# A change to a kernel

A Trainium2 kernel in raw Bass. Each change is traced through the code before it is run; then its result is given, and at the end why.

## The inputs

From the reference program:

~~~python
D_MODEL = 1024
BATCH = 1
SEQ = 1024
DEPTH = 1
N_HEADS = 8
HEAD_DIM = 64
ATTN_WIDTH = N_HEADS * HEAD_DIM
IDX_HEADS = 8
IDX_DIM = 64
IDX_SCALE = (IDX_HEADS ** -0.5) * (IDX_DIM ** -0.5)
TOPK_MAX = 256
Q_BLOCK = 128
POOL_WINDOWS = (2, 4, 8, 16)
POOL_GROUPS = len(POOL_WINDOWS)
POOL_WIDTH = 512
POOL_GROUP_WIDTH = POOL_WIDTH // POOL_GROUPS
N_BRANCHES = 2
D_FF = -(-8 * D_MODEL // (3 * 256)) * 256
RMS_EPS = 1e-6
NEG_BIG = -1e30
IN_COLS = (ATTN_WIDTH, HEAD_DIM, HEAD_DIM, IDX_HEADS * IDX_DIM, IDX_DIM, IDX_HEADS,
           POOL_WIDTH, N_BRANCHES * D_MODEL)
D_IN = int(sum(IN_COLS))
IN_SPLITS = [int(c) for c in np.cumsum(IN_COLS)[:-1]]
kernel_name = "hybrid_dsa_pool_gated_block"
_drawn_inputs = setup_inputs
def setup_inputs(seed: int = 0) -> dict:
    key = jax.random.key(seed)
    ks = jax.random.split(key, 16)
    f32 = jnp.float32
    def w(k, shape, fan_in):
        return jax.random.normal(k, shape, f32) * (fan_in ** -0.5)
    def gain(k, shape):
        return 1.0 + 0.02 * jax.random.normal(k, shape, f32)
    L = DEPTH
    return {
        "x": jax.random.normal(ks[0], (BATCH, SEQ, D_MODEL), f32),
        "norm_mix": gain(ks[1], (L, D_MODEL)),
        "w_in": w(ks[2], (L, D_MODEL, D_IN), D_MODEL),
        "q_norm": gain(ks[3], (L, HEAD_DIM)),
        "k_norm": gain(ks[4], (L, HEAD_DIM)),
        "w_pool_group": w(ks[5], (L, POOL_GROUPS, POOL_GROUP_WIDTH, POOL_GROUP_WIDTH), POOL_GROUP_WIDTH),
        "pool_scale": gain(ks[6], (L, POOL_WIDTH)),
        "w_branch_attn": w(ks[7], (L, ATTN_WIDTH, D_MODEL), ATTN_WIDTH),
        "w_branch_pool": w(ks[8], (L, POOL_WIDTH, D_MODEL), POOL_WIDTH),
        "w_out": w(ks[9], (L, D_MODEL, D_MODEL), D_MODEL),
        "norm_ffn": gain(ks[10], (L, D_MODEL)),
        "w_ffn_gate": w(ks[11], (L, D_MODEL, D_FF), D_MODEL),
        "w_ffn_up": w(ks[12], (L, D_MODEL, D_FF), D_MODEL),
        "w_ffn_down": w(ks[13], (L, D_FF, D_MODEL), D_FF),
    }
def setup_inputs(seed=0):
    import zlib
    import numpy as np
    out = dict(_drawn_inputs(seed))
    spreads = {}
    factors = {'q_norm': 8.0, 'k_norm': 8.0, 'pool_scale': 5.833, 'norm_ffn': 4.348}
    for name, (base, spread) in spreads.items():
        noise = np.random.default_rng([zlib.crc32(name.encode()), seed]).standard_normal(out[name].shape)
        drawn = base * np.exp(spread * noise) if base else spread * noise
        out[name] = __import__('jax').numpy.asarray(drawn.astype(out[name].dtype))
    for name, factor in factors.items():
        out[name] = (out[name] * factor).astype(out[name].dtype)
    return out
~~~

## The kernel

This version passes the check below. Parts that the changes do not touch are left out, as marked.

~~~python
from contextlib import ExitStack
import concourse.bass as bass
from concourse import mybir
F32 = mybir.dt.float32
F32R = mybir.dt.float32r
F16 = mybir.dt.float16
I32 = mybir.dt.int32
U8 = mybir.dt.uint8
ALU = mybir.AluOpType
ACT = mybir.ActivationFunctionType
AX = mybir.AxisListType
P = 128
HALF = 512
SLOT = 1024
# ... lines 15 to 21 left out
    def __init__(self, products, at, i=0, step=0):
        self.slot = at % 2
        self.n = at + step * i
        self.turn = at // 2 + (step // 2) * i
        self.first = at < 2 and step == 0
        self.freed = None if self.first else products[at - 1] + step * i
def hybrid_block(nc, x, norm_mix, w_in, q_norm, k_norm, w_pool_group, pool_scale, w_branch_attn,
                 w_branch_pool, w_out, norm_ffn, w_ffn_gate, w_ffn_up, w_ffn_down, out):
    _, S, D = x.shape
    HD = q_norm.shape[1]
    AW = w_branch_attn.shape[1]
    NH = AW // HD
    PW = w_branch_pool.shape[1]
    G = PW // P
    F = w_ffn_gate.shape[2]
    IH = (w_in.shape[2] - AW - 2 * HD - HD - PW - 2 * D) // (HD + 1)
    NT, KD, KA, KP, NF = S // P, D // P, AW // P, PW // P, F // P
# ... lines 39 to 46 left out
    C_U = C_KI + HD + IH
    C_GA = C_U + PW
    C_GP = C_GA + D
    w_in0 = w_in[0].rearrange("(c p) n -> p c n", p=P)
    w_bp = w_branch_pool[0].rearrange("(c p) n -> p c n", p=P)
    w_ba = w_branch_attn[0].rearrange("(c p) n -> p c n", p=P)
    w_o = w_out[0].rearrange("(c p) n -> p c n", p=P)
    w_g = w_ffn_gate[0].rearrange("(c p) n -> p c n", p=P)
    w_u = w_ffn_up[0].rearrange("(c p) n -> p c n", p=P)
    w_d = w_ffn_down[0].rearrange("(c p) n -> p c n", p=P)
    plan = []
    for b in range(IH // 2):
        plan.append(("qi", b, w_in0[:, :, C_QI + b * P:C_QI + (b + 1) * P], 2))
# ... lines 60 to 83 stand in the diff
    N_QI = PRODUCTS[at["kv", 0]]
    QI_ORDER = [(0, 0), (1, 0), (0, 1), (1, 1), (2, 0), (2, 1), (3, 0), (3, 1)]
    FIRST_SUM = [sum(k + 2 for k in range(g)) + 1 for g in range(G)]
    PRODUCTS[1] = 3
    def product(kind, k, part=0):
        return PRODUCTS[at[kind, k]] + part + 1
    def pooled_in(g):
        return g % 2
    def block(n, i=0, step=0):
        return Block(PRODUCTS, n, i, step)
    ATT = [(t, h) for t in range(NT) for h in range(NH)]
    QH = range(T0, NT)
    IDX = [(t, h) for t in QH for h in range(IH)]
    PIECE = 2
    slots = []
    tied = {}
    def pieces(kind):
        return (KP if kind == "bp" else KD) // PIECE
    for n in range(at["kv", 0], at["ba", 0]):
        kind, k = plan[n][:2]
        per = pieces(kind)
        for q in range(2 * per):
            if kind in ("kv", "q") and q % per == per - 1:
                tied.setdefault(len(slots) + 2, []).append(("turn", kind, k, q // per))
# ... lines 108 to 118 stand in the diff
    IDX_PER_SLOT = 2
    idx = att = turned = prepped = 0
    TOP_BIT = 30
    search = [("sign",)] + [("bit", b) for b in range(TOP_BIT, -1, -1)] + [("select", t) for t in QH]
    found = 0
    s = 0
    while s < n_stream or att < len(ATT) + 3 or turned < NT:
# ... lines 126 to 129 left out
        side.extend(tied.get(s, []))
        for _ in range(IDX_PER_SLOT):
# ... lines 132 to 134 left out
            side.append(("idx", idx))
            us_pe += 2 * (t + 1) * P / 2400
            us_dve = max(us_dve, us_pe) + (t + 1) * P / 960 + 0.1
# ... lines 138 to 148 stand in the diff
            if ready and (us_dve < us_pe + 2 or s >= n_stream):
                if h == 0 and t < T0:
                    side.append(("dist", t))
                    us_dve += 0.2
                if h == 2 and t:
                    side.append(("attend", t - 1))
# ... lines 155 to 179 left out
    with ExitStack() as ctx:
        def sem(name):
            return ctx.enter_context(nc.semaphore(name))
        BASE = (nc.sbuf_base + 63) // 64 * 64
        KB = 1024
        A_CONST = BASE
        A_G = A_CONST + 512 + 2 * KB
        A_STAGE = A_G + 4 * KB
        A_R2 = A_STAGE + 24 * KB
        A_R1 = A_R2 + 64 * KB
        A_SC = A_R1 + 40 * KB
# ... lines 191 to 202 left out
        def sb(name, shape, dt, offset):
            return nc.alloc_sbuf_tensor_at(name, shape, dt, offset=offset)
# ... lines 205 to 210 left out
        gain = sb("gain", [P, D], F32, A_G)
# ... lines 212 to 225 left out
        KW = HD + IH
# ... lines 227 to 256 left out
        a_hi = sb("a_hi", [P, KA, S], F32R, A_R2)
        a_lo = sb("a_lo", [P, KA, S], F32R, A_R2 + 16 * KB)
        k_hi = sb("k_hi", [P, S], F32R, A_R1 + 32 * KB)
        k_lo = sb("k_lo", [P, S], F32R, A_R1 + 36 * KB)
        g_attn = sb("g_attn", [P, KD, S], F32, A_R2 + 32 * KB)
        m_pool = sb("m_pool", [P, KD, S], F32, A_R1)
        m_f = sb("m_f", [P, 2, S], F32, A_R1 + 32 * KB)
# ... lines 264 to 277 stand in the diff
        rs = tiny("rs", NT)
        minus_half = tiny("minus_half", NT)
        w_idx = tiny("w_idx", NT * IH)
        edge = tiny("edge", G * PAD)
# ... lines 282 to 298 left out
        ps = ctx.enter_context(nc.psum_tensor("ps", [P, 8, HALF], F32))
        ga_dram = nc.dram_tensor("ga_scratch", [P, KD, S], F32, kind="Internal").ap()
        mp_dram = nc.dram_tensor("mp_scratch", [P, KD, S], F32, kind="Internal").ap()
        x2_dram = nc.dram_tensor("x2_scratch", [P, NT, D], F32, kind="Internal").ap()
        def pair(b):
            return ps[:, b:b + 2, :].rearrange("p b n -> p (b n)")
        raw_landed = [sem("raw_landed0"), sem("raw_landed1")]
        hi_done, lo_done, products = sem("hi_done"), sem("lo_done"), sem("products")
# ... lines 307 to 327 left out
        ga_stored = [sem("ga_stored0"), sem("ga_stored1")]
# ... lines 329 to 332 left out
        pen_done, dist_done, bias_done = sem("pen_done"), sem("dist_done"), sem("bias_done")
        qk_done, lg_done, nm_done, ex_done = sem("qk_done"), sem("lg_done"), sem("nm_done"), sem("ex_done")
        tp_done, pt_done, pv_done = sem("tp_done"), sem("pt_done"), sem("pv_done")
# ... lines 336 to 349 stand in the diff
        def dist_tile(t):
            return score_tile(t) if t >= T0 else dist01[:, t * P:(2 * t + 1) * P]
        def wait_evac(eng, kind, k, half):
            eng.wait_ge(evac, product(kind, k, half) - N_QI)
        def load(sp, b, src):
            if not b.first:
                sp.wait_ge(hi_done, b.n - 1)
                sp.wait_ge(lo_done, b.n - 1)
            c, n = src.shape[1], src.shape[2]
            dst = raw[:, b.slot, 0:c * n].rearrange("p (c n) -> p c n", c=c)
            sp.dma_start(dst, src).then_inc(raw_landed[b.slot], 16)
        def load_gate_up(sp, i):
            for b in range(2):
                for k, w in enumerate((w_g, w_u)):
                    f = 2 * i + b
                    cols = slice(f * P, (f + 1) * P) if isinstance(f, int) else bass.ds(f * P, P)
# ... lines 366 to 371 stand in the diff
            else:
                eng.wait_ge(products, PRODUCTS[N_DN] + m)
        @engines.sync
        def _(sp):
            for t in range(NT):
                if t >= 4:
                    sp.wait_ge(xn_done, t - 3)
                    sp.wait_ge(sq_done, t - 3)
                sp.dma_start(x_in[:, t % 4, :], x[0, t * P:(t + 1) * P, :]).then_inc(x_landed[t % 4], 16)
                if t == 0:
                    sp.dma_start(gain[:], norm_mix.broadcast_to([P, D])).then_inc(consts_in, 16)
# ... lines 383 to 388 stand in the diff
                load_gate_up(sp, i)
            for j in range(2):
                cols = slice(j * HALF, (j + 1) * HALF)
                load(sp, block(N_DN + j * DR), w_d[:, 0:2, cols])
                with sp.Fori(0, (DR - 1) // 2) as i:
                    for b in range(2):
# ... lines 395 to 402 stand in the diff
        @engines.gpsimd
        def _(pool):
            state = {"n": 0}
            def split_lo(b, width=SLOT):
                pool.wait_ge(hi_done, b.n + 1)
                pool.wait_ge(raw_landed[b.slot], 16 * (b.turn + 1))
                if not b.first:
                    pool.wait_ge(products, b.freed)
                pool.tensor_tensor(w_lo[:, b.slot, :width], raw[:, b.slot, :width],
                                   w_hi[:, b.slot, :width].bitcast(F32), ALU.subtract).then_inc(lo_done, 1)
            def lo_until(n):
                while state["n"] < n:
                    k = state["n"]
                    src = plan[k][2] if k < N_UP else None
                    split_lo(block(k), src.shape[1] * src.shape[2] if src is not None else SLOT)
                    state["n"] += 1
# ... lines 419 to 427 left out
            def rstd(k, n, sums, means, out_, ready, m_done, r_done, count):
                pool.wait_ge(ready, k)
                pool.tensor_scalar(means, sums, 1.0 / count, RMS_EPS, ALU.mult, ALU.add).then_inc(m_done, 1)
# ... lines 431 to 445 left out
            for n, q, side in slots:
# ... lines 447 to 454 left out
                for what, *arg in side:
# ... lines 456 to 459 left out
                    elif what == "window":
# ... lines 461 to 479 left out
                        pool.tensor_tensor(src[:, PAD:2 * PAD], src[:, PAD:2 * PAD], edge[:, g * PAD:(g + 1) * PAD],
                                           ALU.mult).then_inc(win_done, 1)
# ... lines 482 to 493 left out
                    elif what == "mix":
# ... lines 495 to 498 left out
                        cols = slice(half * HALF, (half + 1) * HALF)
# ... lines 500 to 509 left out
            lo_until(at["ba", 0] + 2)
            for j in range(KD):
                if j % 2:
                    lo_until(at["ba", j // 2] + 3)
# ... lines 514 to 524 stand in the diff
        @engines.scalar
        def _(act):
            state = {"n": 0}
            def split_hi(b, width=SLOT):
                act.wait_ge(raw_landed[b.slot], 16 * (b.turn + 1))
                if not b.first:
                    act.wait_ge(products, b.freed)
                    act.wait_ge(lo_done, b.n - 1)
                act.activation(w_hi[:, b.slot, :width], raw[:, b.slot, :width], ACT.Copy).then_inc(hi_done, 1)
            def hi_until(n):
                while state["n"] < n:
                    k = state["n"]
                    src = plan[k][2] if k < N_UP else None
                    split_hi(block(k), src.shape[1] * src.shape[2] if src is not None else SLOT)
                    state["n"] += 1
            act.dma_start(kw_raw[:], w_in0[:, :, C_KI:C_KI + KW]).then_inc(kw_in, 16)
# ... lines 541 to 546 left out
            def indexer_keys(half):
                act.wait_ge(ki_done, half + 1)
                cols = slice(half * HALF, (half + 1) * HALF)
                for o in range(2):
                    act.activation(ki_hi[o * HD:(o + 1) * HD, cols], ps[0:HD, 2 + half, :], ACT.Copy).then_inc(kih_done, 1)
                act.activation(wi_t[HD:KW, cols], ps[HD:KW, 2 + half, :], ACT.Copy, scale=IDX_SCALE).then_inc(wit_done, 1)
            def indexer_queries(u):
                act.wait_ge(products, u + 1)
                b, half = QI_ORDER[u]
                cols = slice(half * HALF, (half + 1) * HALF)
                act.activation(qi[0:HD, 2 * b, cols], ps[0:HD, u % 2, :], ACT.Copy).then_inc(qih_done, 1)
                act.activation(qi[HD:P, 2 * b + 1, cols], ps[HD:P, u % 2, :], ACT.Copy).then_inc(qih_done, 1)
# ... lines 559 to 612 left out
            def probs_out(i):
# ... lines 614 to 618 left out
                act.activation(probs_t[:, i % 2, :W], pair(4)[:, :W], ACT.Copy).then_inc(pt_done, 1)
            def stream_out(kind, k, half):
                multiplied(act, kind, k, half)
                src = ps[:, half, :]
                cols = slice(half * HALF, (half + 1) * HALF)
# ... lines 624 to 628 left out
                elif kind == "u":
# ... lines 630 to 636 left out
                    act.activation(u_raw[:, k % 2, cols], src, ACT.Copy).then_inc(u_copied, 1)
                    act.activation(u_pad[:, PAD + half * HALF:PAD + (half + 1) * HALF], src, ACT.Copy,
                                   scale=1.0 / POOL_WINDOWS[k]).then_inc(evac, 1)
                elif kind == "gp":
# ... lines 641 to 655 stand in the diff
                    act.dma_start(ga_dram[:, k, cols], gate[:, half, :]).then_inc(ga_stored[half], 16)
# ... lines 657 to 663 stand in the diff
                                          bp[:, half, :]).then_inc(mp_stored[half], 16)
                    if kind == "gp" and q == 0 and k:
                        for half in range(2):
                            act.wait_ge(mp_done, 2 * (k - 1) + half + 1)
                            act.dma_start(mp_dram[:, k - 1, half * HALF:(half + 1) * HALF],
                                          bp[:, half, :]).then_inc(mp_stored[half], 16)
                    if q == 0:
                        hi_until(n + 2)
# ... lines 672 to 683 stand in the diff
                for what, *arg in side:
                    if what == "turn":
                        kind, k, half = arg
                        u = 2 * (k + 1) + half if kind == "q" else half
                        act.wait_ge(turned_up, u + 1)
                        dst = (kv_nat[:, 4 * half:4 * half + 4, :] if kind == "kv" else
                               q_nat[:, 4 * half:4 * half + 4, k * P:(k + 1) * P])
                        act.activation(dst, ps[:, 6, :].rearrange("p (t n) -> p t n", t=4), ACT.Copy).then_inc(nat_done, 1)
                    elif what == "idx":
# ... lines 693 to 698 left out
                        act.activation(relu[:, i % 3, :W], pair(2 + 2 * (i % 2))[:, :W], ACT.Relu).then_inc(relu_done, 1)
# ... lines 700 to 705 left out
                    elif what == "mix":
# ... lines 707 to 711 left out
                        act.activation(pt_f[:], ps[:, 7, :], ACT.Copy, scale=psc[:, g:g + 1]).then_inc(ptf_done, 1)
                        act.activation(pt_hi[:, g, half * HALF:(half + 1) * HALF], ps[:, 7, :], ACT.Copy,
                                       scale=psc[:, g:g + 1]).then_inc(pth_done, 1)
                    elif what == "knorm":
                        act.wait_ge(nat_done, 2)
                        act.wait_ge(ptl_done, 2 * G)
                        act.wait_ge(pm_done, 2 * G)
                        act.wait_ge(pll_done, G)
# ... lines 720 to 741 left out
            act.dma_start(gain[:], norm_ffn.broadcast_to([P, D])).then_inc(gain2_in, 16)
            hi_until(at["ba", 0] + 2)
            for j in range(KD):
                if j % 2:
                    hi_until(at["ba", j // 2] + 3)
# ... lines 747 to 799 stand in the diff
                    for b in range(2):
                        step(base + 1 + b + 2 * i, 2 + 2 * b + 4 * i, block(N_DN + base + 2 + b, i, 2))
                if j == 0:
                    step(DR, 0, block(N_DN + DR + 1))
            step(2 * DR - 2, NF - 4, block(N_ALL - 1))
            step(2 * DR - 1, NF - 2, None)
        @engines.tensor
        def _(pe):
            def three(dst, s_hi, s_lo, m_hi_, m_lo_, first, last):
                nc.tensor.matmul(dst, s_hi, m_hi_, start=first, stop=False)
                nc.tensor.matmul(dst, s_hi, m_lo_, start=False, stop=False)
                return nc.tensor.matmul(dst, s_lo, m_hi_, start=False, stop=last)
            def ready(b):
                pe.wait_ge(hi_done, b.n + 1)
                pe.wait_ge(lo_done, b.n + 1)
            def views(b, chunks):
                return (w_hi[:, b.slot, :].rearrange("p (c n) -> p c n", c=chunks),
                        w_lo[:, b.slot, :].rearrange("p (c n) -> p c n", c=chunks))
            def by_half(b, half, bank, hi, lo, chunks=None, width=KD):
                wh, wl = (a[:, b.slot, 0:width * P].rearrange("p (c n) -> p c n", c=width) for a in (w_hi, w_lo))
                cols = slice(half * HALF, (half + 1) * HALF)
                for c in chunks if chunks is not None else range(width):
                    last = three(ps[:, bank, :], wh[:, c, :], wl[:, c, :], hi[:, c, cols], lo[:, c, cols],
                                 c == 0, c == width - 1)
                return last
            def by_column(b, bank, hi, lo):
                for half in range(2):
                    last = by_half(b, half, bank + half, hi, lo)
                return last
            def by_branch(b, bank, k, hi, lo):
                wh, wl = views(b, KA)
                for half in range(2):
                    cols = slice(half * HALF, (half + 1) * HALF)
                    for c in range(KA):
                        last = three(ps[:, bank + half, :], wh[:, c, k * P:(k + 1) * P], wl[:, c, k * P:(k + 1) * P],
                                     hi[:, c, cols], lo[:, c, cols], c == 0, c == KA - 1)
                return last
            def turn(t, src, bank):
                for c in range(KD):
                    last = nc.tensor.transpose(pair(bank)[:, c * P:(c + 1) * P], src[:, c * P:(c + 1) * P], ident[:])
                return last
# ... lines 841 to 928 left out
            for n, q, side in slots:
# ... lines 930 to 948 left out
                for what, *arg in side:
# ... lines 950 to 989 left out
                    elif what == "kturn":
# ... lines 991 to 993 left out
                        for c in range(4):
                            last = nc.tensor.transpose(ps[:, 7, c * P:(c + 1) * P],
                                                       kn[:, 4 * half + c, :, :].rearrange("p a d -> p (a d)"), ident[:])
                        last.then_inc(kt_done, 1)
                    elif what == "qturn":
# ... lines 999 to 1001 left out
                        for c in range(KA):
                            last = nc.tensor.transpose(ps[:, 7, c * P:(c + 1) * P], q_s[:, c * P:(c + 1) * P], ident[:])
                        last.then_inc(qt_done, 1)
# ... lines 1005 to 1012 left out
                    elif what == "aturn":
# ... lines 1014 to 1016 left out
                        for c in range(KA):
                            last = nc.tensor.transpose(ps[:, 7, c * P:(c + 1) * P], q_nat[:, t, c * P:(c + 1) * P],
                                                       ident[:])
                        last.then_inc(at_done, 1)
            pe.wait_ge(evac, PRODUCTS[at["ba", 0]] - N_QI)
            pe.wait_ge(al_done, NT)
            pe.wait_ge(ah_done, NT)
            for j in range(KD):
                b = block(at["ba", j // 2])
                ready(b)
# ... lines 1027 to 1090 stand in the diff
                return nc.vector.tensor_tensor(dst, a, b, ALU.subtract)
            for g, w in enumerate(POOL_WINDOWS):
                for k in range(PAD):
# ... lines 1094 to 1097 left out
            minus(kw_lo[:], kw_raw[:], kw_hi[:].bitcast(F32)).then_inc(kwl_done, 1)
            def indexer_keys(half):
                cols = slice(half * HALF, (half + 1) * HALF)
                dve.wait_ge(kih_done, 2 * half + 2)
                dve.wait_ge(wit_done, half + 1)
                for o in range(2):
                    minus(ki_lo[o * HD:(o + 1) * HD, cols], ps[0:HD, 2 + half, :],
                          ki_hi[0:HD, cols].bitcast(F32)).then_inc(kil_done, 1)
            def indexer_queries(u):
                b, half = QI_ORDER[u]
                cols = slice(half * HALF, (half + 1) * HALF)
                dve.wait_ge(qih_done, 2 * u + 1)
                minus(qi[HD:P, 2 * b, cols], ps[0:HD, u % 2, :], qi[0:HD, 2 * b, cols].bitcast(F32)).then_inc(qil_done, 1)
                dve.wait_ge(qih_done, 2 * u + 2)
                minus(qi[0:HD, 2 * b + 1, cols], ps[HD:P, u % 2, :],
                      qi[HD:P, 2 * b + 1, cols].bitcast(F32)).then_inc(qil_done, 1)
            dve.wait_ge(consts_in, 16 * 6)
            for t in range(NT + 1):
                if t < NT:
# ... lines 1117 to 1120 left out
                    nc.vector.scalar_tensor_tensor(xn[:, t % 2, :], x_in[:, t % 4, :], rs[:, t:t + 1], gain[:],
                                                   ALU.mult, ALU.mult).then_inc(xn_done, 1)
# ... lines 1123 to 1237 left out
            for n, q, side in slots:
                for what, *arg in side:
# ... lines 1240 to 1277 left out
                    elif what == "qturn":
                        t = arg[0]
                        for o in range(2):
                            dve.wait_ge(qh_done, 2 * t + o + 1)
                            rows, other = slice(o * HD, (o + 1) * HD), slice((1 - o) * HD, (2 - o) * HD)
                            nc.vector.scalar_tensor_tensor(q_st[other, t % 2, o::2, :],
                                                           ps[rows, 7, :].rearrange("p (c n) -> p c n", c=NH // 2),
                                                           gq[rows, :], q_st[rows, t % 2, o::2, :].bitcast(F32),
                                                           ALU.mult, ALU.subtract).then_inc(ql_done, 1)
# ... lines 1287 to 1290 left out
                    elif what == "attend":
# ... lines 1292 to 1296 left out
                        nc.vector.tensor_tensor(q_nat[:, t, :].rearrange("p (h d) -> p h d", h=NH),
                                                ps[:, 6, :].rearrange("p (h d) -> p h d", h=NH),
                                                row_inv[:].unsqueeze(2).broadcast_to([P, NH, HD]),
                                                ALU.mult).then_inc(an_done, 1)
# ... lines 1301 to 1306 left out
            dve.wait_ge(mp_loaded, 16)
            for j in range(KD):
                multiplied(dve, "ba", j // 2, j % 2)
                dve.wait_ge(ga_loaded[j], 16)
                if j >= 2:
                    dve.wait_ge(ml_done, j - 1)
# ... lines 1313 to 1339 stand in the diff
                for b in range(2):
                    f = 2 * i + b
# ... lines 1342 to 1348 stand in the diff
            def act_lo(m, f, s, first=False):
                dve.wait_ge(ach_done, 2 * m + s + 1)
                if not first:
                    slot_free(dve, m, s)
# ... lines 1353 to 1359 stand in the diff
                with dve.Fori(0, (NF - 2) // 2) as i:
                    for b in range(2):
                        act_lo(j * DR + 1 + i, 2 + 2 * i + b, b)
                if j == 0:
# ... lines 1364 to 1371 stand in the diff
                                            ALU.add).then_inc(y_done, 1)
_INS = ["x", "norm_mix", "w_in", "q_norm", "k_norm", "w_pool_group", "pool_scale", "w_branch_attn",
        "w_branch_pool", "w_out", "norm_ffn", "w_ffn_gate", "w_ffn_up", "w_ffn_down"]
_OUTS = [((1, 1024, 1024), "float32")]
def kernel(**inputs):
# ... lines 1377 to 1382 left out
    for name in _INS:
        a = _np.ascontiguousarray(inputs[name])
        arrays[f"in_{name}_dram"] = a
        args.append(nc.dram_tensor(f"in_{name}_dram", a.shape, _mybir.dt.from_np(a.dtype), kind="ExternalInput").ap())
    for i, (shape, dtype) in enumerate(_OUTS):
        dt = _mybir.dt.from_np(_np.dtype(dtype))
        args.append(nc.dram_tensor(f"out_{i}_dram", shape, dt, kind="ExternalOutput").ap())
# ... lines 1390 to 1393 left out
~~~

## The check

Each version is built for the chip and then run in the instruction-level simulator with its race detector on. The run must end, and the outputs must be finite and agree with the reference within bounds. A version can fail by a data race, a semaphore race, a deadlock, NaN or inf, wrong values, a read of memory that it has not written, or a refusal by the build. The simulator fills memory that was never written with NaN and refuses most reads of bytes that still belong to an earlier tile.

## Change 1, to the kernel above

~~~diff
--- before.py
+++ after.py
@@ -60,24 +60,30 @@
     plan.append(("kv", 0, w_in0[:, :, C_KV:C_KV + 2 * HD], 2))
     for c in range(KA):
         plan.append(("q", c, w_in0[:, :, C_Q + c * P:C_Q + (c + 1) * P], 2))
+    def gate_attn(j):
+        plan.append(("ga", j, w_in0[:, :, C_GA + j * P:C_GA + (j + 1) * P], 2))
+    EARLY_GA = G + 1
     for g in range(G):
         plan.append(("u", g, w_in0[:, :, C_U + g * P:C_U + (g + 1) * P], 2))
-    plan.append(("ga", 0, w_in0[:, :, C_GA:C_GA + P], 2))
+        gate_attn(g)
+    gate_attn(G)
     for j in range(KD):
         plan.append(("gp", j, w_in0[:, :, C_GP + j * P:C_GP + (j + 1) * P], 2))
         plan.append(("bp", j, w_bp[:, :, j * P:(j + 1) * P], 2))
-    for j in range(1, KD):
-        plan.append(("ga", j, w_in0[:, :, C_GA + j * P:C_GA + (j + 1) * P], 2))
+    for j in range(EARLY_GA, KD):
+        gate_attn(j)
     for jj in range(KD // 2):
         plan.append(("ba", jj, w_ba[:, :, jj * 2 * P:(jj + 1) * 2 * P], 2))
-    for j in range(2):
+    QUARTERS = [(half, j) for half in range(2) for j in range(2)]
+    for g, (half, j) in enumerate(QUARTERS):
         for m in range(KD // 2):
-            plan.append(("wo", 4 * j + m, w_o[:, 2 * m:2 * m + 2, j * HALF:(j + 1) * HALF], 1))
+            plan.append(("wo", KD // 2 * g + m, w_o[:, 2 * m:2 * m + 2, j * HALF:(j + 1) * HALF], 1))
     at = {(kind, k): n for n, (kind, k, _, _) in enumerate(plan)}
     N_UP = len(plan)
     N_DN = N_UP + 2 * NF
     DR = NF // 2
     N_ALL = N_DN + 2 * DR
+    DOWN_TILES = [(t + NT // 2) % NT for t in range(NT)]
     PRODUCTS = [0]
     for n in range(N_ALL):
         PRODUCTS.append(PRODUCTS[-1] + (plan[n][3] if n < N_UP else 1))
@@ -108,11 +114,12 @@
             if kind == "u" and q == 2 * per - 1:
                 e = len(slots)
                 tied.setdefault(e + 2, []).append(("window", k))
-                tied.setdefault(e + 10, []).insert(0, ("pooled", k))
-                tied.setdefault(e + 12, []).append(("mix", k, 0))
-                tied.setdefault(e + 14, []).append(("mix", k, 1))
+                late = 10 + 2 * k
+                tied.setdefault(e + late, []).insert(0, ("pooled", k))
+                tied.setdefault(e + late + 2, []).append(("mix", k, 0))
+                tied.setdefault(e + late + 4, []).append(("mix", k, 1))
                 if k == G - 1:
-                    start_att = e + 18
+                    start_att = e + late + 7
             slots.append((n, q, []))
     n_stream = len(slots)
     us_pe = us_dve = 0.0
@@ -138,11 +145,11 @@
             idx += 1
         if s == start_att:
             side += [("knorm",), ("qnorm", 0)]
-        if s == start_att + 2:
+        if s == start_att + 5:
             side += [("kturn", 0), ("qscale", 0)]
-        if s == start_att + 4:
+        if s == start_att + 7:
             side += [("kturn", 1), ("qturn", 0)]
-        if s > start_att + 5 and att < len(ATT) + 3:
+        if s > start_att + 9 and att < len(ATT) + 3:
             i = att
             t, h = ATT[i] if i < len(ATT) else (NT, i - len(ATT))
             ready = t < T0 or t == NT or found >= TOP_BIT + 3 + t - T0
@@ -264,14 +271,14 @@
         m_hi = sb("m_hi", [P, KD, S], F32R, A_SC)
         m_lo = sb("m_lo", [P, KD, S], F32R, A_SC + 32 * KB)
         x2 = sb("x2", [P, NT, D], F32, A_R2)
-        xn2 = sb("xn2", [P, 2, D], F32, A_R1)
+        xn2 = sb("xn2", [P, 2, D], F32, A_R1 + 24 * KB)
         h2_hi = sb("h2_hi", [P, KD, S], F32R, A_SC)
         h2_lo = sb("h2_lo", [P, KD, S], F32R, A_SC + 32 * KB)
         act_t = sb("act_t", [P, NF, S], F32, A_R2)
         silu = sb("silu", [P, 2, S], F32, A_R2 + 88 * KB)
         x2b = sb("x2b", [P, NT, D], F32, A_SC)
-        ac_hi = sb("ac_hi", [P, 2, S], F32R, A_SC + 32 * KB)
-        ac_lo = sb("ac_lo", [P, 2, S], F32R, A_SC + 40 * KB)
+        ac_hi = sb("ac_hi", [P, 2, S], F32R, A_R2 + 96 * KB)
+        ac_lo = sb("ac_lo", [P, 2, S], F32R, A_SC + 64 * KB)
         y = sb("y", [P, NT, HALF], F32, A_SC + 48 * KB)
         ssq = tiny("ssq", NT)
         ms = tiny("ms", NT)
@@ -336,14 +343,15 @@
         ri_done, an_done, at_done, ah_done, al_done = (sem("ri_done"), sem("an_done"), sem("at_done"),
                                                        sem("ah_done"), sem("al_done"))
         ga_loaded = [sem(f"ga_loaded{j}") for j in range(KD)]
-        mp_loaded, x_loaded, gain2_in = sem("mp_loaded"), sem("x_loaded"), sem("gain2_in")
+        x_loaded = [sem("x_loaded0"), sem("x_loaded1")]
+        mp_loaded, gain2_in = sem("mp_loaded"), sem("gain2_in")
         mg_done, mf_done, mh_done, ml_done = sem("mg_done"), sem("mf_done"), sem("mh_done"), sem("ml_done")
         x2_done, x2_stored, x2_loaded = sem("x2_done"), sem("x2_stored"), sem("x2_loaded")
         sq2_done, ms2_done, rs2_done = sem("sq2_done"), sem("ms2_done"), sem("rs2_done")
         xn2_done, tr2_done, xh2_done, xl2_done = sem("xn2_done"), sem("tr2_done"), sem("xh2_done"), sem("xl2_done")
         silu_done, act_done = sem("silu_done"), sem("act_done")
         ach_done, acl_done, ac_used = sem("ach_done"), sem("acl_done"), sem("ac_used")
-        y_done, y_stored = sem("y_done"), sem("y_stored")
+        summed, y_done, y_stored = sem("summed"), sem("y_done"), sem("y_stored")
         engines = ctx.enter_context(nc.Block())
         def score_tile(t):
             return scores[:, SC_AT[t]:SC_AT[t] + (t + 1) * P]
@@ -366,6 +374,8 @@
                     load(sp, block(N_UP + 2 * b + k, i, 4), w[:, :, cols])
         def multiplied(eng, kind, k, part=0):
             eng.wait_ge(products, product(kind, k, part))
+        def turned_x2(t):
+            return pair((4 if t < NT // 2 else 0) + 2 * (t % 2))
         def slot_free(eng, m, s):
             if s == 0:
                 eng.wait_ge(ac_used, m)
@@ -383,6 +393,12 @@
                 if t in (3, 4):
                     load(sp, block(t - 3), plan[t - 3][2])
             for n in range(2, N_UP):
+                if n == at["ba", 2]:
+                    sp.wait_ge(products, PRODUCTS[at["ba", 0]])
+                    for half in range(2):
+                        sp.wait_ge(ga_stored[half], 16 * KD)
+                    for j in range(KD):
+                        sp.dma_start(g_attn[:, j, :], ga_dram[:, j, :]).then_inc(ga_loaded[j], 16)
                 load(sp, block(n), plan[n][2])
             load_gate_up(sp, 0)
             with sp.Fori(1, NF // 2) as i:
@@ -395,8 +411,8 @@
                         load(sp, block(N_DN + j * DR + 1 + b, i, 2),
                              w_d[:, bass.ds(2 + 2 * b + 4 * i, 2), cols])
             for j in range(2):
-                for t in range(NT):
-                    sp.wait_ge(y_done, j * NT + t + 1)
+                for k, t in enumerate(DOWN_TILES):
+                    sp.wait_ge(y_done, j * NT + k + 1)
                     sp.dma_start(out[0, t * P:(t + 1) * P, j * HALF:(j + 1) * HALF],
                                  y[:, t, :]).then_inc(y_stored, 16)
             sp.wait_ge(y_stored, 16 * 2 * NT)
@@ -514,11 +530,11 @@
                 pool.wait_ge(mh_done, j + 1)
                 pool.tensor_tensor(m_lo[:, j, :], m_f[:, j % 2, :], m_hi[:, j, :].bitcast(F32),
                                    ALU.subtract).then_inc(ml_done, 1)
-            lo_until(N_UP)
+            first_wo = at["wo", 0]
+            lo_until(first_wo + KD + 2)
             for t in range(NT):
                 rstd(t + 1, 1, ssq[:, t:t + 1], ms[:, t:t + 1], rs[:, t:t + 1], sq2_done, ms2_done, rs2_done, D)
-            split_lo(block(N_UP))
-            split_lo(block(N_UP + 1))
+                lo_until({1: first_wo + KD + 3, 3: N_UP + 1, 5: N_UP + 2}.get(t, 0))
             with pool.Fori(0, (N_ALL - N_UP - 2) // 2) as i:
                 split_lo(block(N_UP + 2, i, 2))
                 split_lo(block(N_UP + 3, i, 2))
@@ -641,15 +657,16 @@
                     if k:
                         act.wait_ge(mp_done, 2 * (k - 1) + half + 1)
                     else:
-                        act.wait_ge(ga_stored[half], 16)
+                        act.wait_ge(ga_stored[half], 16 * EARLY_GA)
                     act.activation(gate[:, half, :], src, ACT.Sigmoid).then_inc(evac, 1)
                 elif kind == "bp":
                     if k:
                         act.wait_ge(mp_stored[half], 16 * k)
                     act.activation(bp[:, half, :], src, ACT.Copy).then_inc(evac, 1)
                 elif kind == "ga":
-                    if k >= 1:
+                    if k >= EARLY_GA:
                         act.wait_ge(mp_done, 2 * KD - 1 + half)
+                    if k:
                         act.wait_ge(ga_stored[half], 16 * k)
                     act.activation(gate[:, half, :], src, ACT.Sigmoid).then_inc(evac, 1)
                     wait_evac(act, "ga", k, half)
@@ -657,7 +674,7 @@
             for n, q, side in slots:
                 if n is not None:
                     kind, k = plan[n][:2]
-                    if kind == "ga" and q == 0 and k == 1:
+                    if kind == "ga" and q == 0 and k == EARLY_GA:
                         for half in range(2):
                             act.wait_ge(mp_done, 2 * (KD - 1) + half + 1)
                             act.dma_start(mp_dram[:, KD - 1, half * HALF:(half + 1) * HALF],
@@ -672,12 +689,7 @@
                     half, piece = divmod(q, pieces(kind))
                     if piece == pieces(kind) - 1:
                         stream_out(kind, k, half)
-                    if n == at["ba", 0] - 1 and q == 2 * pieces(kind) - 1:
-                        for half in range(2):
-                            act.wait_ge(ga_stored[half], 16 * KD)
-                        for j in range(KD):
-                            act.dma_start(g_attn[:, j, :], ga_dram[:, j, :]).then_inc(ga_loaded[j], 16)
-                    if n == at["ga", 2] and q == 0:
+                    if n == at["ga", EARLY_GA + 1] and q == 0:
                         for half in range(2):
                             act.wait_ge(mp_stored[half], 16 * KD)
                         act.dma_start(m_pool[:], mp_dram).then_inc(mp_loaded, 16)
@@ -747,53 +759,64 @@
                 act.wait_ge(mf_done, j + 1)
                 act.activation(m_hi[:, j, :], m_f[:, j % 2, :], ACT.Copy).then_inc(mh_done, 1)
             act.wait_ge(mf_done, KD)
-            act.dma_start(x2[:], x[0].rearrange("(t p) d -> p t d", p=P)).then_inc(x_loaded, 16)
-            hi_until(N_UP)
-            for t in range(NT + 1):
-                if t < NT:
-                    act.wait_ge(x2_done, NT + t + 1)
+            for half in range(2):
+                act.dma_start(x2[:, 4 * half:4 * half + 4, :],
+                              x[0, half * HALF:(half + 1) * HALF, :].rearrange("(t p) d -> p t d", p=P)
+                              ).then_inc(x_loaded[half], 16)
+            first_wo = at["wo", 0]
+            hi_until(first_wo + KD + 2)
+            for t in [0, 1, 2, 3, None, 4, 5, 6, 7, NT]:
+                if t is None:
+                    s = 3
+                elif t < NT:
+                    s = t - 1 if t % 4 else None
+                    act.wait_ge(x2_done, 4 + t + 1 if t < 4 else 8 + t + 1)
                     if t >= 2:
                         act.wait_ge(tr2_done, t - 1)
                     act.activation(xn2[:, t % 2, :], x2[:, t, :], ACT.Square,
                                    accum_out=ssq[:, t:t + 1]).then_inc(sq2_done, 1)
                     act.dma_start(x2_dram[:, t, :], x2[:, t, :]).then_inc(x2_stored, 16)
-                if t >= 1:
-                    s = t - 1
+                else:
+                    s = NT - 1
+                if s is not None:
                     act.wait_ge(tr2_done, s + 1)
                     act.activation(h2_hi[:, :, s * P:(s + 1) * P],
-                                   pair(4 + 2 * (s % 2)).rearrange("p (c n) -> p c n", c=KD),
+                                   turned_x2(s).rearrange("p (c n) -> p c n", c=KD),
                                    ACT.Copy).then_inc(xh2_done, 1)
-                if t in (1, 2):
-                    split_hi(block(N_UP + t - 1))
+                if t == 2:
+                    hi_until(first_wo + KD + 3)
+                if t is None:
+                    hi_until(N_UP + 2)
             def gate_up(i):
                 for b in range(2):
                     split_hi(block(N_UP + 2 + 2 * b, i, 4))
                     act.wait_ge(products, PRODUCTS[N_UP] + 4 * i + 2 * b + 1)
                     if not isinstance(i, int):
                         act.wait_ge(act_done, 2 * i + b - 1)
-                    act.activation(silu[:, b, :], pair(4 * b), ACT.Silu).then_inc(silu_done, 1)
+                    act.activation(silu[:, b, :], pair(4 * (1 - b)), ACT.Silu).then_inc(silu_done, 1)
                     split_hi(block(N_UP + 3 + 2 * b, i, 4))
             gate_up(0)
             with act.Fori(1, NF // 2) as i:
                 gate_up(i)
-            act.wait_ge(xl2_done, NT)
             def act_hi_split(m, f, s, first=False):
                 if not first:
                     slot_free(act, m, s)
                     act.wait_ge(acl_done, 2 * m + s - 1)
+                else:
+                    act.wait_ge(act_done, 2)
                 src = act_t[:, f, :] if isinstance(f, int) else act_t[:, bass.ds(f, 1), :].rearrange("p o n -> p (o n)")
                 act.activation(ac_hi[:, s, :], src, ACT.Copy).then_inc(ach_done, 1)
-            act.wait_ge(act_done, NF)
+            act_hi_split(0, 0, 0, True)
+            act_hi_split(0, 1, 1, True)
             act.wait_ge(products, PRODUCTS[N_DN])
             act.wait_ge(x2_stored, 16 * NT)
             act.dma_start(x2b[:], x2_dram).then_inc(x2_loaded, 16)
-            act_hi_split(0, 0, 0, True)
-            act_hi_split(0, 1, 1, True)
             def step(m, f, nxt):
                 act_hi_split(m, f, 0)
                 if nxt is not None:
                     split_hi(nxt)
                 act_hi_split(m, f + 1, 1)
+            act.wait_ge(act_done, NF)
             for j in range(2):
                 base = j * DR
                 with act.Fori(0, (DR - 1) // 2 - j) as i:
@@ -1027,64 +1050,84 @@
                 if j >= 4:
                     pe.wait_ge(mg_done, j - 3)
                 by_branch(b, 2 * (j % 4), j % 2, a_hi, a_lo).then_inc(products, 1)
-            def by_token(b, m, hi, lo, first, last_block, free=None):
-                wh, wl = views(b, 2)
-                for c in range(2):
-                    for t in range(NT):
-                        if free is not None and first and c == 0:
-                            pe.wait_ge(free, t + 1)
-                        rows = slice(t * P, (t + 1) * P)
-                        last = three(ps[:, t, :], hi[:, 2 * m + c, rows], lo[:, 2 * m + c, rows], wh[:, c, :],
-                                     wl[:, c, :], first and c == 0, last_block and c == 1)
-                return last
-            pe.wait_ge(ml_done, KD)
-            pe.wait_ge(mh_done, KD)
-            pe.wait_ge(mg_done, KD)
-            for j in range(2):
+            def turn_x2(t, bank):
+                pe.wait_ge(xn2_done, t + 1)
+                if t % 4 >= 2:
+                    pe.wait_ge(xl2_done, t - 1)
+                turn(t, xn2[:, t % 2, :], bank).then_inc(tr2_done, 1)
+            pe.wait_ge(mg_done, 6)
+            for g, (half, j) in enumerate(QUARTERS):
                 for m in range(KD // 2):
-                    b = block(at["wo", 4 * j + m])
+                    b = block(at["wo", KD // 2 * g + m])
                     ready(b)
-                    by_token(b, m, m_hi, m_lo, m == 0, m == KD // 2 - 1, x2_done if j else None).then_inc(products, 1)
-            for t in range(NT):
-                pe.wait_ge(xn2_done, t + 1)
-                if t >= 2:
-                    pe.wait_ge(xl2_done, t - 1)
-                turn(t, xn2[:, t % 2, :], 4 + 2 * (t % 2)).then_inc(tr2_done, 1)
+                    if g == 0:
+                        pe.wait_ge(mh_done, 2 * m + 2)
+                        pe.wait_ge(ml_done, 2 * m + 2)
+                    if g == 1 and m == 0:
+                        pe.wait_ge(mg_done, KD)
+                    if g == 3 and m == 0:
+                        pe.wait_ge(xl2_done, NT // 2)
+                    wh, wl = views(b, 2)
+                    for k in range(4):
+                        if g >= 2 and m == 0:
+                            pe.wait_ge(x2_done, 4 * (g - 2) + k + 1)
+                        rows = slice((4 * half + k) * P, (4 * half + k + 1) * P)
+                        for c in range(2):
+                            last = three(ps[:, 4 * j + k, :], m_hi[:, 2 * m + c, rows], m_lo[:, 2 * m + c, rows],
+                                         wh[:, c, :], wl[:, c, :], m == 0 and c == 0, m == KD // 2 - 1 and c == 1)
+                    last.then_inc(products, 1)
+                    if g == 2:
+                        turn_x2(m, 4 + 2 * (m % 2))
+            pe.wait_ge(xh2_done, NT // 2)
+            for k in range(2):
+                ready(block(N_UP + k))
+                pe.wait_ge(x2_done, 4 * 3 + 2 * k + 1)
+                by_half(block(N_UP + k), 0, 4 + 2 * k, h2_hi, h2_lo)
+                pe.wait_ge(x2_done, 4 * 3)
+                for t in (4 + 2 * k, 5 + 2 * k):
+                    turn_x2(t, 2 * (t % 2))
+            pe.wait_ge(xh2_done, NT)
             pe.wait_ge(xl2_done, NT)
-            pe.wait_ge(xh2_done, NT)
-            def gate_up(i):
-                for b in range(2):
-                    if not isinstance(i, int):
-                        pe.wait_ge(act_done, 2 * i + b - 1)
-                    for k in range(2):
-                        blk = block(N_UP + 2 * b + k, i, 4)
-                        ready(blk)
-                        by_column(blk, 4 * b + 2 * k, h2_hi, h2_lo).then_inc(products, 1)
-            gate_up(0)
+            pe.wait_ge(x2_done, 4 * 4)
+            for k in range(2):
+                by_half(block(N_UP + k), 1, 5 + 2 * k, h2_hi, h2_lo).then_inc(products, 1)
+            def gate_up(i, b):
+                if not isinstance(i, int):
+                    pe.wait_ge(act_done, 2 * i + b - 1)
+                for k in range(2):
+                    blk = block(N_UP + 2 * b + k, i, 4)
+                    ready(blk)
+                    by_column(blk, 4 * (1 - b) + 2 * k, h2_hi, h2_lo).then_inc(products, 1)
+            gate_up(0, 1)
             with pe.Fori(1, NF // 2) as i:
-                gate_up(i)
-            pe.wait_ge(act_done, NF)
-            def down(blk, c0, first, last_block, free=None):
+                gate_up(i, 0)
+                gate_up(i, 1)
+            def down(blk, c0, j, first, last_block):
                 ready(blk)
                 wh, wl = views(blk, 2)
                 for c in range(2):
                     pe.wait_ge(ach_done, c0 + c + 1)
                     pe.wait_ge(acl_done, c0 + c + 1)
-                    for t in range(NT):
-                        if free is not None and c == 0:
-                            pe.wait_ge(free, t + 1)
+                    for k, t in enumerate(DOWN_TILES):
+                        if first and c == 0:
+                            if j:
+                                pe.wait_ge(y_done, k + 1)
+                            elif k % 4 == 0:
+                                pe.wait_ge(act_done, NF - 1 + k // 4)
                         rows = slice(t * P, (t + 1) * P)
                         last = three(ps[:, t, :], ac_hi[:, c, rows], ac_lo[:, c, rows], wh[:, c, :], wl[:, c, :],
                                      first and c == 0, last_block and c == 1)
+                        if last_block and c == 1 and k < NT - 1:
+                            last.then_inc(summed, 1)
                     last.then_inc(products if c else ac_used, 1)
             for j in range(2):
                 base = j * DR
-                down(block(N_DN + base), 2 * base, True, False, y_done if j else None)
+                down(block(N_DN + base), 2 * base, j, True, False)
                 with pe.Fori(0, (DR - 1) // 2 - 1) as i:
                     for b in range(2):
-                        down(block(N_DN + base + 1 + b, i, 2), 2 * base + 2 + 2 * b + 4 * i, False, False)
-                down(block(N_DN + base + DR - 2), 2 * (base + DR - 2), False, False)
-                down(block(N_DN + base + DR - 1), 2 * (base + DR - 1), False, True)
+                        down(block(N_DN + base + 1 + b, i, 2), 2 * base + 2 + 2 * b + 4 * i, j, False, False)
+                down(block(N_DN + base + DR - 2), 2 * (base + DR - 2), j, False, False)
+                down(block(N_DN + base + DR - 1), 2 * (base + DR - 1), j, False, True)
         @engines.vector
         def _(dve):
             def minus(dst, a, b):
@@ -1313,27 +1356,37 @@
                 nc.vector.tensor_tensor(m_f[:, j % 2, :], pair(2 * (j % 4)), g_attn[:, j, :], ALU.mult).then_inc(mg_done, 1)
                 dve.wait_ge(mg_done, j + 1)
                 nc.vector.tensor_tensor(m_f[:, j % 2, :], m_f[:, j % 2, :], m_pool[:, j, :], ALU.add).then_inc(mf_done, 1)
-            dve.wait_ge(x_loaded, 16)
-            for j in range(2):
-                multiplied(dve, "wo", 4 * j + 3)
-                for t in range(NT):
+            dve.wait_ge(x_loaded[0], 16)
+            def x_plus(g):
+                half, j = QUARTERS[g]
+                multiplied(dve, "wo", KD // 2 * (g + 1) - 1)
+                dve.wait_ge(x_loaded[half], 16)
+                for k in range(4):
                     cols = slice(j * HALF, (j + 1) * HALF)
-                    nc.vector.tensor_tensor(x2[:, t, cols], ps[:, t, :], x2[:, t, cols], ALU.add).then_inc(x2_done, 1)
+                    nc.vector.tensor_tensor(x2[:, 4 * half + k, cols], ps[:, 4 * j + k, :], x2[:, 4 * half + k, cols],
+                                            ALU.add).then_inc(x2_done, 1)
+            def norm_half(half):
+                dve.wait_ge(x2_done, 4 * 2 * (half + 1))
+                for t in range(4 * half, 4 * half + 5):
+                    if t < 4 * half + 4:
+                        dve.wait_ge(rs2_done, t + 1)
+                        if t >= 2:
+                            dve.wait_ge(tr2_done, t - 1)
+                        nc.vector.scalar_tensor_tensor(xn2[:, t % 2, :], x2[:, t, :], rs[:, t:t + 1], gain[:],
+                                                       ALU.mult, ALU.mult).then_inc(xn2_done, 1)
+                    if t > 4 * half:
+                        s = t - 1
+                        dve.wait_ge(xh2_done, s + 1)
+                        tile = slice(s * P, (s + 1) * P)
+                        minus(h2_lo[:, :, tile], turned_x2(s).rearrange("p (c n) -> p c n", c=KD),
+                              h2_hi[:, :, tile].bitcast(F32)).then_inc(xl2_done, 1)
+            x_plus(0)
+            x_plus(1)
             dve.wait_ge(gain2_in, 16)
-            dve.wait_ge(x2_done, 2 * NT)
-            for t in range(NT + 1):
-                if t < NT:
-                    dve.wait_ge(rs2_done, t + 1)
-                    if t >= 2:
-                        dve.wait_ge(tr2_done, t - 1)
-                    nc.vector.scalar_tensor_tensor(xn2[:, t % 2, :], x2[:, t, :], rs[:, t:t + 1], gain[:],
-                                                   ALU.mult, ALU.mult).then_inc(xn2_done, 1)
-                if t >= 1:
-                    s = t - 1
-                    dve.wait_ge(xh2_done, s + 1)
-                    tile = slice(s * P, (s + 1) * P)
-                    minus(h2_lo[:, :, tile], pair(4 + 2 * (s % 2)).rearrange("p (c n) -> p c n", c=KD),
-                          h2_hi[:, :, tile].bitcast(F32)).then_inc(xl2_done, 1)
+            norm_half(0)
+            x_plus(2)
+            x_plus(3)
+            norm_half(1)
             dve.wait_ge(x2_stored, 16 * NT)
             dve.wait_ge(tr2_done, NT)
             def gate_up(i):
@@ -1342,7 +1395,7 @@
                     dve.wait_ge(silu_done, f + 1)
                     dve.wait_ge(products, PRODUCTS[N_UP] + 4 * i + 2 * b + 2)
                     dst = act_t[:, f, :] if isinstance(f, int) else act_t[:, bass.ds(f, 1), :].rearrange("p o n -> p (o n)")
-                    nc.vector.tensor_tensor(dst, pair(4 * b + 2), silu[:, b, :], ALU.mult).then_inc(act_done, 1)
+                    nc.vector.tensor_tensor(dst, pair(4 * (1 - b) + 2), silu[:, b, :], ALU.mult).then_inc(act_done, 1)
             gate_up(0)
             with dve.Fori(1, NF // 2) as i:
                 gate_up(i)
@@ -1353,7 +1406,6 @@
                 src = act_t[:, f, :] if isinstance(f, int) else act_t[:, bass.ds(f, 1), :].rearrange("p o n -> p (o n)")
                 minus(ac_lo[:, s, :], src, ac_hi[:, s, :].bitcast(F32)).then_inc(acl_done, 1)
             dve.wait_ge(act_done, NF)
-            dve.wait_ge(products, PRODUCTS[N_DN])
             act_lo(0, 0, 0, True)
             act_lo(0, 1, 1, True)
             for j in range(2):
@@ -1364,8 +1416,11 @@
                     act_lo(DR, 0, 0)
                     act_lo(DR, 1, 1)
                     dve.wait_ge(x2_loaded, 16)
-                dve.wait_ge(products, PRODUCTS[N_DN] + DR * (j + 1))
-                for t in range(NT):
+                for k, t in enumerate(DOWN_TILES):
+                    if k < NT - 1:
+                        dve.wait_ge(summed, (NT - 1) * j + k + 1)
+                    else:
+                        dve.wait_ge(products, PRODUCTS[N_DN] + DR * (j + 1))
                     if j:
                         dve.wait_ge(y_stored, 16 * NT)
                     nc.vector.tensor_tensor(y[:, t, :], ps[:, t, :], x2b[:, t, j * HALF:(j + 1) * HALF],
~~~

### Trace

**Step 1. Hunks in order.**
- Plan: `ga` blocks 0..4 interleave with `u`, and 5..7 follow `gp`/`bp`. `wo` grows from 8 to 16 blocks, ordered by `QUARTERS`. `DOWN_TILES` is new.
- Slots: pooled/mix move to `late = 10 + 2 * k`; start_att, kturn, qturn and attention move later.
- Buffers: xn2 goes to A_R1+24 KB, ac_hi to A_R2+96 KB, ac_lo to A_SC+64 KB.
- Semaphores: x_loaded becomes a pair; `summed` is new. `turned_x2` gives banks 4-7 for t<4 and 0-3 otherwise.
- sp: loads g_attn before block ba 2; y is stored in DOWN_TILES order.
- pool: lo splits are interleaved with rstd.
- act: the gate waits use EARLY_GA; x2 is loaded in halves; the Square/h2_hi loop is reordered with hi splits inside it; act_hi_split starts earlier.
- PE: wo runs in quarters with x2 transposes inside quarter 2; the first gate/up halves are early; gate_up banks are swapped; `down` signals `summed`.
- DVE: x_plus, norm_half, swapped banks, summed waits.

**Step 2. Sizes.** KD = NT = 8, KA = KP = G = 4, NF = 2816/128 = 22, DR = 11, EARLY_GA = 5. `wo` block index is 4g+m. With f = `at["wo", 0]`, N_UP = f+16.

**Step 3. Can the gate buffer be overwritten before its store?** ga0 writes first. ga k waits `ga_stored[half]` at 16*k. gp0 waits 16*5, after stores 0..4. gp k waits mp_done, and ga5 waits mp_done 15 (half 0) or 16 (half 1) plus ga_stored 80. Each use is covered by the printed waits. Where gate lies is left out.

**Step 4. Do pooled and window cross?** With e0 the last slot of u0, e1 = e0+16. pooled(k) falls at e_k+10+2k, so +10, +12, +14, while window(k+1) falls at e_k+18. The pooled step precedes in every case. mix(3,1) is at e3+20, and bp0 begins at e3+25 after ga3, ga4 and gp0 (8 slots each). knorm at e3+23 follows the last mix. The bodies of window and pooled are left out.

**Step 5. g_attn load on sp.** Blocks ba 0 and ba 1 are already queued when sp stops at ba 2. The wait is `PRODUCTS[at["ba", 0]]`, all products before ba, then ga_stored 16*8. In the slot for ga7, act asks `hi_until(n + 2)`, which is block ba 0 and no further. No block that sp is holding back is needed for the stores, so this wait can be met.

**Step 6. xn2 over m_pool and silu.** xn2 covers A_R1+24..32 KB, the last two m_pool chunks, and equals A_R2+88..96 KB, silu. act waits `mf_done, KD` before any Square, so m_pool reads are over. silu is written after products N_UP+1, which PE gives after `xl2_done, NT`, hence after every transpose. Both overlaps are ordered.

**Step 7. Banks of wo quarters 0 and 1.** The ba results j=4..7 sit in pairs 0, 2, 4, 6. Quarter 0 writes banks 0-3 after `mg_done, 6`, covering j=4 and 5. Quarter 1 writes 4-7 after `mg_done, KD`. m_hi and m_lo chunks 2m and 2m+1 are covered by `2 * m + 2`. Correct.

**Step 8. Quarter 2 operands other than weights.** Block f+8+m goes to banks 0-3, with x2_done k+1 waited for at m=0. After each m comes `turn_x2(m, 4 + 2 * (m % 2))`. DVE produces xn2 only after x_plus(1), so banks 4-7 have been read. The transposes for m=2,3 wait xl2_done 1 and 2. The destination agrees with `turned_x2`.

**Step 9. Are the quarter-2 weight splits issued in time?** PE order in this quarter is: ready(f+8), multiply, turn 0; ready(f+9), multiply, turn 1; ready(f+10), multiply, turn 2; ready(f+11), multiply, turn 3. `ready` waits `hi_done, b.n + 1`, so block f+11 needs hi_done f+12. The printed act code increments hi_done once per `split_hi`.

act by hand:
- `hi_until(first_wo + KD + 2)` means f+10: blocks through f+9 are split. The last split needs the product of f+7 and no transpose, so it is met.
- t=0: x2_done 5, Square 0.
- t=1: Square 1; s=0, wait tr2_done 1 (turn 0, after f+8), copy.
- t=2: tr2_done 1, Square 2; s=1, wait tr2_done 2 (turn 1, after f+9), copy; then `hi_until(first_wo + KD + 3)` = f+11, which splits block f+10 only.
- t=3: tr2_done 2, Square 3; s=2, wait tr2_done 3 (turn 2, after f+10). All met.
- t=None: s=3. The first statement is `act.wait_ge(tr2_done, s + 1)`, value 4. Only after the copy does `if t is None: hi_until(N_UP + 2)` split f+11.

tr2_done 4 comes from turn_x2(3), which PE reaches only after `ready(block f+11)`. That needs hi_done f+12, and hi_done stands at f+11.

**Step 10. Does any other path break the circle?** Could hi_until have run further earlier? Its target is exclusive (`while state["n"] < n`). The preceding ba loop reaches at most `at["ba", 3] + 3` = f+2, and then f+10. Is there another split at t=3? The only two are `t == 2` and `t is None`. Could pool help? It calls `lo_until(N_UP + 1)` after rstd t=3, but split_lo itself waits `hi_done, b.n + 1`, so it too stops at f+11. Could PE pass the multiply? Its instructions for `m` precede the `if g == 2` call in program order, and the wait stands ahead of them. Could tr2_done be raised elsewhere? The printed code increments it only in turn_x2, and its old loop is removed. DVE in norm_half(0) at t=4, s=3 waits xh2_done 4, which act has not given. The circle is closed: act waits for PE's fourth transpose, and PE waits for act's split of f+11. It does not depend on timing.

**Step 11. Remaining places, briefly.** ac_hi shares A_R1+32..40 KB with m_f, whose last read by act precedes `mh_done, KD`; PE's wo products cover it. ac_lo (A_SC+64..72 KB) lies beyond h2_lo, which ends at 64 KB, but inside y (48..80 KB); y would first be written after the last products of j=0, while `act_lo(DR, 0, 0)` writes ac_lo before that. y[:, t, :] is 2 KB per tile, so y spans 16 KB, 48..64 KB, and ends where ac_lo begins. That corrects the overlap: there is none. `summed` carries 7 increments per j, matching `(NT - 1) * j + k + 1`.

**Step 12. Weighing.** No fault before the wo phase appears in the printed lines; the left-out buffer placements cannot be judged. The stall at quarter 2, m=3 is met on every schedule: hi_done f+12 and tr2_done 4 each need the other first. The forecast is a deadlock in the run, with act, PE, pool, DVE and later sp stopped.

Verdict before the run: it deadlocks (chance of passing: 3 in 100).

### Result

The version deadlocked.

~~~text
DeadlockException: Deadlock detected!
simulate(): machine quiescent with 7 timeline(s) still parked — deadlock:
  Core 0: ACT waits for PE, PE waits for ACT.
  The program has branches, so an instruction said to be still to come may never run.
  Core 0: ACT is stuck at I-2272 (Activation, kernel.py:783): tr2_done (Sem216) is 3 and must be >= 4. PE I-6600 (Matmult, kernel.py:862) would add 1, but comes 33 instructions after I-6566, where PE is stuck; 4 more instructions would add to it.
  Core 0: PE is stuck at I-6566 (EventSemaphore, just before kernel.py:832): hi_done (Sem102) is 52 and must be >= 53. ACT I-2276 (Activation, kernel.py:549) would add 1, but comes 2 instructions after I-2272, where ACT is stuck; 20 more instructions would add to it.
  Core 0: PL is stuck at I-997 (EventSemaphore, just before kernel.py:427): hi_done (Sem102) is 52 and must be >= 53. ACT I-2276 (Activation, kernel.py:549) would add 1, but comes 2 instructions after I-2272, where ACT is stuck; 20 more instructions would add to it.
  Core 0: DVE is stuck at I-9462 (TensorTensor, kernel.py:1134): xh2_done (Sem217) is 3 and must be >= 4. ACT I-2272 (Activation, kernel.py:783) would add 1, but ACT is stuck at it; 4 more instructions would add to it.
  Core 0: SP is stuck at I-327 (EventSemaphore, just before kernel.py:368): hi_done (Sem102) is 52 and must be >= 53. ACT I-2276 (Activation, kernel.py:549) would add 1, but comes 2 instructions after I-2272, where ACT is stuck; 20 more instructions would add to it.
~~~

## Trying a fix

Step 9 found it: ACT's tr2_done 3 of 4 is the `t is None` wait, and PE's hi_done 52 of 53 is block f+11's `ready`. The split must precede that wait; at `t == 2` its counts are already guaranteed, so one higher target suffices.

~~~diff
--- before.py
+++ after.py
@@ -785,5 +785,5 @@
                                    ACT.Copy).then_inc(xh2_done, 1)
                 if t == 2:
-                    hi_until(first_wo + KD + 3)
+                    hi_until(first_wo + KD + 4)
                 if t is None:
                     hi_until(N_UP + 2)
~~~

At `t == 2`, tr2_done 2 implies the product of f+9, and pool has split f+9, so f+11 can be split. Pool follows after rstd 3, which needs only Square 3 and tr2_done 2. Quarter 3 and the early gate halves then resolve on paper. What remains is risk the stall hid: the later buffers, especially ac_lo beside left-out placements, and the summed counts. A pass is likely. Chance of passing: 88 in 100.

The patched version passed the check.

The run confirms that splitting block f+11 at `t == 2` ends the cycle and that no second fault showed in the simulator; the patched version was not run on a chip. The patch cures the fault without a new wait, but ACT's Square 3 now stands behind that split.

Two wordings are too strong. "its counts are already guaranteed" leaves out `raw_landed`, whose load may still be in flight, though it can always complete. "needs only Square 3 and tr2_done 2" leaves out x2_done 8 and Pool's own split of f+10, which also precede rstd 3.

## Why change 1 failed

The deciding rule comes from the code and the message: each queue runs its waits in order, so a split that another engine needs before it can raise a count has to stand ahead of the wait for that count. In the kernel before the change, `hi_until(N_UP)` split every `wo` block before the Square and transpose loop. A chip would hang too: the circle lies in program order and semaphore counts, not timing.

The trace in hindsight. The forecast before the first run was right. Step 9 decided it, and step 10 closed the ways out: `hi_until` has an exclusive target, Pool's split also waits on hi_done, and tr2_done rises only in `turn_x2`.

Step 11 first put y at "48..80 KB" and corrected itself to 48..64 KB, which is right: 8 tiles of 2 KB.

Steps 3 and 4 leave the placement of gate and the bodies of window and pooled open, since those lines are not printed. The failing run stopped in the `wo` phase, and the patched version, which changes only when one block is split, settles those doubts for the simulator.

To carry over. When weight blocks and transposes are interleaved on one engine, list for each transpose the blocks it follows there, and check that the engine splitting those blocks does so before it waits for that transpose; remember that `hi_until(n)` stops at block n-1.
